# A change to a kernel

A Trainium2 kernel in Tile for eight cores. Each change is traced through the code before it is run; then its result is given, and at the end why.

## The inputs

From the reference program:

~~~python
D_MODEL = 1024
BATCH = 1
SEQ = 512
DEPTH = 2
HEAD_DIM = 64
ROPE_THETA = 10000.0
NORM_EPS = 1e-6
NEG = -1e30
BRANCH_W = D_MODEL // 2
N_BRANCH = 4
NSA_HEADS = BRANCH_W // HEAD_DIM
NSA_KV = 2
NSA_R = NSA_HEADS // NSA_KV
CMP_LEN = 32
CMP_STRIDE = 16
CMP_HIDDEN = 256
SEL_LEN = 64
SEL_TOPK = 16
NSA_WINDOW = 512
SEL_Q_CHUNK = 32
FORCE_BONUS = 1e3
SWA_HEADS = BRANCH_W // HEAD_DIM
SWA_KV = 2
SWA_R = SWA_HEADS // SWA_KV
SWA_WINDOW = 128
Q_BLOCK = 128
CONV_CH = BRANCH_W
CONV_WIDTH = 31
POOL_CH = BRANCH_W
POOL_WINDOWS = (2, 4, 8, 16)
POOL_GROUPS = 4
POOL_GROUP_CH = POOL_CH // POOL_GROUPS
D_FF = ((8 * D_MODEL // 3) + 127) // 128 * 128
FFN_CONV_WIDTH = 3
IN_SIZES = (
    NSA_HEADS * HEAD_DIM,
    3 * 2 * NSA_KV * HEAD_DIM,
    3 * NSA_HEADS,
    SWA_HEADS * HEAD_DIM,
    2 * SWA_KV * HEAD_DIM,
    2 * CONV_CH,
    POOL_CH,
)
IN_COLS = sum(IN_SIZES)
kernel_name = "hybrid_nsa_conformer_pool_swa_block"
_drawn_inputs = setup_float32
def setup_float32(seed: int = 0) -> dict:
    key = jax.random.key(0)
    ks = jax.random.split(key, 24)
    f32 = jnp.float32
    L = DEPTH
    def nrm(k, shape, scale):
        return jax.random.normal(k, shape, f32) * scale
    return {
        "x": nrm(ks[0], (BATCH, SEQ, D_MODEL), 1.0),
        "norm_mix_pre": 1.0 + nrm(ks[1], (L, D_MODEL), 0.05),
        "norm_mix_post": 1.0 + nrm(ks[2], (L, D_MODEL), 0.05),
        "norm_ffn_pre": 1.0 + nrm(ks[3], (L, D_MODEL), 0.05),
        "norm_ffn_post": 1.0 + nrm(ks[4], (L, D_MODEL), 0.05),
        "w_in": nrm(ks[5], (L, D_MODEL, IN_COLS), D_MODEL ** -0.5),
        "nsa_cmp_pos": nrm(ks[6], (L, 2, CMP_LEN, HEAD_DIM), 0.1),
        "nsa_cmp_w1": nrm(ks[7], (L, 2, CMP_LEN * HEAD_DIM, CMP_HIDDEN), (CMP_LEN * HEAD_DIM) ** -0.5),
        "nsa_cmp_w2": nrm(ks[8], (L, 2, CMP_HIDDEN, HEAD_DIM), CMP_HIDDEN ** -0.5),
        "swa_sinks": nrm(ks[9], (L, SWA_HEADS), 0.5),
        "conv_w": nrm(ks[10], (L, CONV_WIDTH, CONV_CH), CONV_WIDTH ** -0.5),
        "conv_b": nrm(ks[11], (L, CONV_CH), 0.01),
        "conv_ln_g": 1.0 + nrm(ks[12], (L, CONV_CH), 0.05),
        "conv_ln_b": nrm(ks[13], (L, CONV_CH), 0.01),
        "pool_w": nrm(ks[14], (L, POOL_GROUPS, POOL_GROUP_CH, POOL_GROUP_CH), POOL_GROUP_CH ** -0.5),
        "pool_scale": 1.0 + nrm(ks[15], (L, POOL_CH), 0.1),
        "w_branch": nrm(ks[16], (L, N_BRANCH, BRANCH_W, D_MODEL), BRANCH_W ** -0.5),
        "w_gate": nrm(ks[17], (L, D_MODEL, N_BRANCH * D_MODEL), D_MODEL ** -0.5),
        "w_o": nrm(ks[18], (L, D_MODEL, D_MODEL), D_MODEL ** -0.5),
        "ffn_w_up": nrm(ks[19], (L, D_MODEL, 2 * D_FF), D_MODEL ** -0.5),
        "ffn_conv_w": nrm(ks[20], (L, FFN_CONV_WIDTH, 2 * D_FF), FFN_CONV_WIDTH ** -0.5),
        "ffn_conv_b": nrm(ks[21], (L, 2 * D_FF), 0.01),
        "ffn_w_down": nrm(ks[22], (L, D_FF, D_MODEL), D_FF ** -0.5),
    }
def setup_float32(seed=0):
    import zlib
    import numpy as np
    out = dict(_drawn_inputs(seed))
    spreads = {}
    factors = {'swa_sinks': 7.055, 'conv_b': 4.637, 'conv_ln_b': 8.0, 'ffn_conv_b': 4.932}
    for name, (base, spread) in spreads.items():
        noise = np.random.default_rng([zlib.crc32(name.encode()), seed]).standard_normal(out[name].shape)
        drawn = base * np.exp(spread * noise) if base else spread * noise
        out[name] = jnp.asarray(drawn.astype(out[name].dtype))
    for name, factor in factors.items():
        out[name] = (out[name] * factor).astype(out[name].dtype)
    return out
def setup_inputs():
    return {k: jnp.asarray(v).astype(jnp.bfloat16) for k, v in setup_float32(0).items()}
~~~

## The kernel

This version passes the check below. Parts that the changes do not touch are left out, as marked.

~~~python
from contextlib import ExitStack
import numpy as np
import ml_dtypes
from concourse import mybir
import concourse.bass as bass
BF = mybir.dt.bfloat16
F32 = mybir.dt.float32
I32 = mybir.dt.int32
AF = mybir.ActivationFunctionType
ALU = mybir.AluOpType
AX = mybir.AxisListType
G8 = [list(range(8))]
# ... lines 13 to 31 left out
def _tables():
# ... lines 33 to 37 left out
    C = np.concatenate([C64, C64], 0)
    S = np.concatenate([S64, S64], 0)
    rope = np.stack([C * 0.125, C, S * 0.125, S], 1)
    ident = np.eye(128)
# ... lines 42 to 51 left out
    ca = np.concatenate([ident, ones], 1)
# ... lines 53 to 72 left out
    for h in range(8):
        gsel[h, :, [h, 8 + h, 16 + h]] = 0.5
# ... lines 75 to 81 stand in the diff
        self.tags = {}
        self.last = 0.0
    def op(self, eng, outs, ins, cost, lat=100.0):
        t = self.clk[eng]
        for a in ins:
            t = max(t, self.ready.get(a.name, 0.0))
        for a in outs:
# ... lines 89 to 100 stand in the diff
class PlannedEngine:
    def __init__(self, eng, key, plan):
        self._eng, self._key, self._plan = eng, key, plan
    def __getattr__(self, name):
# ... lines 105 to 107 left out
        key, plan = self._key, self._plan
        def call(*args, **kw):
            outs = [kw[k] for k in ("out", "accum_out") if kw.get(k) is not None]
            rest = [a for a in args if isinstance(a, bass.AP)]
            if "out" not in kw and rest:
                outs.append(rest.pop(0))
            ins = rest + [v for k, v in kw.items() if isinstance(v, bass.AP) and k not in ("out", "accum_out")]
            n = outs[0].free_size()
            if name == "tensor_reduce" or name == "reduce_sum" or name == "reduce_max":
                n = ins[0].free_size()
            if name == "dma_start":
# ... lines 119 to 125 stand in the diff
                psum = any(a.space == bass.MemoryType.PSUM for a in outs[:1] + ins)
                wide = psum or any(a.dtype == F32 and a.free_size() > 4 for a in outs[:1] + ins)
# ... lines 128 to 133 left out
                plan.op(key, outs, ins, c if key == "DVE" else 2 * c)
            return fn(*args, **kw)
        return call
class Planned:
    def __init__(self, nc, plan):
        self._nc = nc
        self.vector = PlannedEngine(nc.vector, "DVE", plan)
        self.scalar = PlannedEngine(nc.scalar, "ACT", plan)
        self.gpsimd = PlannedEngine(nc.gpsimd, "POOL", plan)
        self.sync = PlannedEngine(nc.sync, "DMA", plan)
    def __getattr__(self, name):
        return getattr(self._nc, name)
def kernel(tc, ins, outs):
    real_nc = tc.nc
    plan = Plan()
# ... lines 149 to 160 left out
    with es:
        cst = es.enter_context(tc.sbuf_pool(name="cst", bufs=1))
        wp = es.enter_context(tc.sbuf_pool(name="wp", bufs=1))
        ap = es.enter_context(tc.sbuf_pool(name="ap", bufs=1))
        hp = es.enter_context(tc.sbuf_pool(name="hp", bufs=2))
        tp = es.enter_context(tc.sbuf_pool(name="tp", bufs=2))
        pp = es.enter_context(tc.psum_pool(name="pp", bufs=1))
        def ps_mm(shape=(128, 256), dt=F32):
            t = pp.tile(list(shape), dt, name="mm", tag="mm", bufs=7)
# ... lines 170 to 182 left out
        W = {}
        held = {}
        def wtile(shape, dt, name, tag=None):
            tag = tag or name
            t = wp.tile(shape, dt, name=name, tag=tag)
            plan.reuse(t, held.get(tag))
            held[tag] = t
            return t
        xf = wtile([128, 4, 1024], BF, name="xf", tag="wu")
        nc.sync.dma_start(out=xf[:, 0:2], in_=ins["x"][0, 0:256, :].rearrange("(i p) d -> p i d", p=128))
        xr = wtile([32, 2, 1024], BF, name="xr", tag="wd")
        ca = cst.tile([128, 256], BF, name="ca")
        nc.sync.dma_start(out=ca[:], in_=ca_d[:, :])
        ident = ca[:, 0:128]
        ones = ca[:, 128:256]
# ... lines 198 to 203 stand in the diff
            g64 = (sp_pid // 4) * 64
# ... lines 205 to 257 stand in the diff
        perm = cb[:, 0:128]
        mdiag = cb[:, 128:256]
        mprev = cb[:, 256:384]
        iddup = cb[:, 384:448]
        prow = cst.tile([16, 2, 128], BF, name="prow")
        nc.gpsimd.dma_start(out=prow[:], in_=ins["nsa_cmp_pos"].rearrange("l o (i a) d -> i (l o) (a d)", a=2))
        nc.gpsimd.dma_start(out=crow[0:31, :, 1], in_=ins["conv_w"].rearrange("l r c -> r l c"))
        nc.gpsimd.dma_start(out=crow[0:30, :, 0], in_=ins["conv_w"][:, 1:31].rearrange("l r c -> r l c"))
        for j, nm in enumerate(("conv_b", "conv_ln_g", "conv_ln_b", "pool_scale")):
            nc.gpsimd.dma_start(out=crow[31 + j:32 + j], in_=ins[nm][:, :].unsqueeze(0).unsqueeze(2).to_broadcast([1, 2, 2, 64]))
        nc.gpsimd.dma_start(out=cb[:], in_=cb_d[:, :])
        rope = cst.tile([128, 4, 512], BF, name="rope")
        nc.gpsimd.dma_start(out=rope[:], in_=rope_d[:, :, :])
        idf = cst.tile([128, 128], F32, name="idf")
        nc.gpsimd.dma_start(out=idf[:], in_=idf_d[:, :])
        cmask = cst.tile([128, 2, 4, 32], F32, name="cmask")
        nc.gpsimd.dma_start(out=cmask[:], in_=cm_d[:, :].rearrange("p (a i n) -> p a i n", a=2, i=4))
        band = cst.tile([128, 3, 128], BF, name="band")
        nc.gpsimd.dma_start(out=band[:], in_=pool_d[:, :].rearrange("(g p) (a t) -> p g a t", p=128, a=3)[:, bass.ds(ac_pid // 2, 1)].squeeze(1))
        gsel = cst.tile([128, 24], F32, name="gsel")
        nc.gpsimd.dma_start(out=gsel[:], in_=gsel_d[:, :].rearrange("(h p) c -> p h c", p=128)[:, bass.ds(ac_pid, 1)].squeeze(1))
        sink = cst.tile([128, 2], BF, name="sink")
# ... lines 280 to 291 left out
        def gvec(kind, l):
            return gn[:, :, 2 * kind + l].unsqueeze(2).to_broadcast([128, 8, 32])
        def newton(v, n, name):
# ... lines 295 to 297 left out
            for _ in range(2):
# ... lines 299 to 303 left out
        def mm(out, lhsT, rhs, start, stop, share=1, **kw):
            n = rhs.free_size() * (4 if rhs.dtype == F32 else 1)
            plan.op("PE", [out], [lhsT, rhs], max(27.0, n / 1.95 / share), 150.0)
            nc.tensor.matmul(out, lhsT=lhsT, rhs=rhs, start=start, stop=stop, **kw)
        def tr(out, in_, idn):
            n = in_.shape[0] * (4 if in_.dtype == F32 else 1)
            plan.op("PE", [out], [in_, idn], max(27.0, n / 1.95), 150.0)
            nc.tensor.transpose(out, in_, idn)
        def sig(name):
            EV[name] = plan.last
        threads = []
        warm = pp.tile([128, 512], F32, name="warm")
        wsrc = cst.tile([128, 512], BF, name="wsrc")
        nc.vector.memset(wsrc[:], 0.5)
        def spawn(prio, gen):
            threads.append([prio, 0.0, None, gen])
        NOW, DEP = 0, 1
        def run():
            while threads:
                best = None
                now = plan.clk["PE"]
# ... lines 325 to 333 left out
                t = best[1]
                gap = best[0][0] - now
                if gap > 600.0:
                    for _ in range(int((gap - 300.0) * 0.75 / 263.0)):
                        nc.tensor.matmul(warm[:], lhsT=ident, rhs=wsrc[:], start=True, stop=True)
                plan.clk["PE"] = best[0][0]
                plan.last = 0.0
                try:
                    y = next(t[3])
                except StopIteration:
                    threads.remove(t)
                    y = None
# ... lines 346 to 352 stand in the diff
                c_.remote_dma_broadcast_einops(dst, src, remote_sem=recv, **kw)
                c_.wait_inc(recv, 16, acquire=[dst])
            t = max(plan.ready.get(src.name, 0.0) + 1000.0, plan.clk["DMA"]) + dst.nbytes() / 360.0
            plan.clk["DMA"] = t
            plan.ready[dst.name] = t + 900.0
            plan.last = max(plan.last, t + 900.0)
# ... lines 359 to 366 left out
        def norm_send(kind, l, h, name, ev):
            x = xT[h]
# ... lines 369 to 371 left out
            nc.vector.tensor_tensor(xg[:], x[:], gvec(kind, l), ALU.mult)
            yield DEP
            rr = rstd_of(sq, EPS)
            hT = tp.tile([128, 8, 32], BF, name="hT")
            nc.vector.tensor_tensor(hT[:], xg[:], rr, ALU.mult)
            hl = hp.tile([128, 8, 8, 32], BF, name=name)
            bcast(hl[:], hT[:], h, repeat="R p k f -> S p k R f")
            hall[name, l, h] = hl
            sig(ev)
        def resid(ps, kind, l, h, eps):
# ... lines 382 to 384 left out
            nc.vector.tensor_tensor(mg[:], ps[:], gvec(kind, l), ALU.mult)
            yield DEP
# ... lines 387 to 389 left out
            nc.vector.tensor_tensor(xT[h][:], xT[h][:], mr[:], ALU.add)
            yield DEP
        hall = {}
        xT = [cst.tile([128, 8, 32], F32, name=f"xT{h}") for h in range(2)]
        sqj = wtile([128, 2, 1024], BF, name="sqj", tag="wb")
        xn = wtile([128, 4, 1024], BF, name="xn", tag="wo")
        def norm_all(h):
# ... lines 397 to 400 left out
            rs = newton(ss, 2, "rs")
            for i in range(2):
                nc.vector.tensor_scalar(xn[:, 2 * h + i], xf[:, 2 * h + i], rs[:, i:i + 1], None, ALU.mult)
            yield DEP
            hl = hp.tile([128, 8, 8, 32], BF, name="hall")
            for i in range(2):
                px = ps_mm([128, 8, 128], BF)
                for k in range(8):
                    tr(px[:, k], xn[:, 2 * h + i, k * 128:(k + 1) * 128], ident)
                nc.vector.tensor_tensor(hl[:].rearrange("p k r t -> p k (r t)")[:, :, i * 128:(i + 1) * 128], px[:],
                                        gn[:, :, 0].unsqueeze(2).to_broadcast([128, 8, 128]), ALU.mult)
                yield NOW
            hall["hall", 0, h] = hl
            sig(f"hall0{h}")
        def load_x():
            yield "c00"
            for h in range(2):
                px = ps_mm([128, 8, 32], BF)
                for k in range(8):
# ... lines 420 to 427 stand in the diff
        lnp = cst.tile([128, 2, 2], F32, name="lnp")
        snk = cst.tile([128, 2, 2], F32, name="snk")
        def consts():
            pc2 = ps_sm([128, 2, 16], BF)
            for l in range(2):
                nc.tensor.transpose(pc2[:, l], prow[:, l], ident[0:16, 0:16])
            nc.vector.tensor_copy(ppos[:], pc2[:])
            pc = ps_sm([128, 2, 36], BF)
            for l in range(2):
                nc.tensor.transpose(pc[:, l, 0:35], crow[:, l].rearrange("r a c -> r (a c)"), ident[0:35, 0:35])
# ... lines 438 to 441 left out
            diag1(0)
        blk2 = cst.tile([128, 2], BF, name="blk2")
# ... lines 444 to 446 left out
        cc = cst.tile([128, 544], BF, name="cc")
        nc.gpsimd.memset(cc[:], 0.0)
        ub = cst.tile([128, 6, 514], BF, name="ub")
# ... lines 450 to 465 left out
        def diag1(l):
            cdiag = wtile([128, 16, 64], BF, name="cdiag", tag="cdiag")
            nc.vector.scalar_tensor_tensor(
                cdiag[:], iddup.unsqueeze(1).to_broadcast([128, 16, 64]), 0.5,
                cpar[:, l, 0:32:2].unsqueeze(2).to_broadcast([128, 16, 64]), ALU.mult, ALU.mult)
            W[l, "cdiag"] = cdiag
        def diag2(l):
            fdiag = wtile([128, 6, 3, 128], BF, name="fdiag", tag="fdiag")
            for t in range(6):
                sz = 128 if t < 4 else 96
                for j in range(3):
                    nc.gpsimd.tensor_scalar(fdiag[0:sz, t, j, 0:sz], ident[0:sz, 0:sz], fpar[0:sz, t, l, j:j + 1], None, ALU.mult)
            W[l, "fdiag"] = fdiag
        def flat(t, k):
            return t[:, k].rearrange("p r t -> p (r t)")
        def M(l, h):
# ... lines 482 to 484 left out
            Wt, w1 = W[l, "W"], W[l, "w1"]
# ... lines 486 to 576 left out
        def C(l, h):
# ... lines 578 to 581 left out
            w2, xal, qs = W[l, "w2"], W[l, h, "xal"], W[l, h, "qs"]
            nc.vector.tensor_copy(hsel[:, :, 16 * h:16 * h + 16], xal[:, bass.ds(dv_g * 4, 4), 4:12].bitcast(BF))
            sig(f"hs{l}{h}")
            yield DEP
            pk = ps_mm([128, 2, 64])
            for ht in range(2):
                mm(pk[0:64, 0, 0:32], w2[:, 0, ht], hsel[:, ht], ht == 0, ht == 1)
            for ht in range(2):
                mm(pk[0:32, 1, :], hsel[:, 2 + ht], w2[:, 1, ht], ht == 0, ht == 1)
            nc.vector.tensor_scalar(kcT[0:64, h], pk[0:64, 0, 0:32], 0.5, None, ALU.mult)
            nc.vector.tensor_scalar(vc[0:32, h], pk[0:32, 1, :], 0.5, None, ALU.mult)
            yield DEP
# ... lines 594 to 600 left out
            nc.vector.tensor_tensor(scm[:], scm[:], cmx[:].unsqueeze(2).to_broadcast([128, 2, 32]), ALU.subtract)
            pcm = tp.tile([128, 2, 32], F32, name="pcm")
            nc.scalar.activation(pcm[:], scm[:], AF.Exp)
            yield DEP
            csum = tp.tile([128, 2], F32, name="csum")
            nc.vector.reduce_sum(csum[:], pcm[:], axis=AX.X)
            pcb = tp.tile([128, 2, 32], BF, name="pcb")
            nc.vector.tensor_tensor(pcb[:], pcm[:], cmask[:, 1, 2 * h:2 * h + 2], ALU.mult)
            yield DEP
            ptc = ps_mm([32, 2, 128], BF)
            for i in range(2):
                tr(ptc[:, i], pcb[:, i], ident)
            nc.vector.tensor_copy(pcT[0:32, h], ptc[:])
            W[l, h, "cmp"] = csum
            sig(f"cmp{l}{h}")
        def A(l, h):
# ... lines 617 to 619 left out
            Wt = W[l, "W"]
            hh = hall["hall", l, h]
# ... lines 622 to 624 left out
            for j in range(2):
                for k in range(8):
                    mm(pqk[:, j], Wt[:, k, j * 128:(j + 1) * 128], flat(hh, k), k == 0, k == 7)
                yield NOW
# ... lines 629 to 632 left out
            W[l, h, "qs"] = qs
            sig(f"q{l}{h}")
            def rope_in(src, n, ti):
                t1 = tp.tile([128, n, 256], BF, name=f"t1{n}")
                nc.vector.tensor_tensor(t1[:], src, rope[:, ti:ti + n, ts], ALU.mult)
                t2 = tp.tile([128, n, 256], BF, name=f"t2{n}")
                nc.vector.tensor_tensor(t2[:], src, rope[:, 2 + ti:2 + ti + n, ts], ALU.mult)
                return t1, t2
            def rope_mm(t1, t2, n):
                pr_ = ps_mm([128, n, 256])
                mm(pr_[:], ident, t1[:], True, False)
                mm(pr_[:], perm, t2[:], False, True)
                return pr_
            rk = rope_in(kwt[:, ts].unsqueeze(1), 1, 1)
            rq = rope_in(qk[:], 2, 0)
            gat = tp.tile([128, 2, 24], F32, name="gat")
            for i2 in range(2):
                i = 2 * h + i2
                pt = ps_mm([128, 344])
                for k in range(8):
                    mm(pt[:], flat(hh, k)[:, i2 * 128:(i2 + 1) * 128], Wt[:, k, 512:856], k == 0, k == 7)
                nc.scalar.activation(vtok[:, i], pt[:, 0:320], AF.Copy)
                nc.scalar.activation(gat[:, i2], pt[:, 320:344], AF.Tanh, scale=0.5)
                yield NOW
                if i2 == 0:
                    pr_ = rope_mm(*rk, 1)
                    nc.scalar.activation(kwr[:, ts], pr_[:, 0], AF.Copy)
                    pr_ = rope_mm(*rq, 2)
                    nc.scalar.activation(qr[:, ts], pr_[:, 0], AF.Copy)
                    nc.scalar.activation(ksr[0:64, ts], pr_[0:64, 1], AF.Copy)
                    nc.vector.tensor_copy(kdr[64:128, ts], pr_[64:128, 1])
            ga = tp.tile([128, 2, 3], F32, name="ga")
            nc.vector.scalar_tensor_tensor(gat[:], gat[:], 1.0, gsel[:].unsqueeze(1).to_broadcast([128, 2, 24]), ALU.add, ALU.mult)
            nc.vector.reduce_sum(ga[:], gat[:].rearrange("p i (b h) -> p i b h", b=3), axis=AX.X)
            sig(f"kv{l}{h}")
            yield DEP
            st = {}
            def scores(i2):
                i = 2 * h + i2
                n = (i + 1) * 128
                qi = slice(i * 128, n)
                sm = tp.tile([128, 4], F32, name="sums")
                nm = tp.tile([128, 2], F32, name="nm")
                P = tp.tile([128, 2, 512], BF, name="P")
                S2 = ps_mm([128, 2, 256]) if h == 0 else None
                for b, kk in enumerate((ksr, kwr)):
                    S = S2[:, b] if h == 0 else ps_mm([128, 512])[:, :]
                    mm(S[:, 0:n], qr[:, qi], kk[:, 0:n], True, False)
                    mm(S[:, i * 128:n], ident, mdiag, False, True)
                    if h:
                        nc.vector.tensor_reduce(nm[:, b:b + 1], S[:, 0:n], axis=AX.X, op=ALU.max, negate=True)
                        nc.scalar.activation(P[:, b, 0:n], S[:, 0:n], AF.Exp, bias=nm[:, b:b + 1], accum_out=sm[:, b:b + 1])
                if h == 0:
                    nc.vector.tensor_reduce(nm[:], S2[:, :, 0:n], axis=AX.X, op=ALU.max, negate=True)
                    for b in range(2):
                        nc.scalar.activation(P[:, b, 0:n], S2[:, b, 0:n], AF.Exp, bias=nm[:, b:b + 1], accum_out=sm[:, b:b + 1])
                nd = 1 if i == 0 else 2
                j0 = i + 1 - nd
                Sd = ps_mm([128, 2, 128])
                mm(Sd[:, 0:nd], qr[:, qi], kdr[:, j0 * 128:n], True, False)
                mm(Sd[:, nd - 1], ident, mdiag, False, nd == 1)
                if nd == 2:
                    mm(Sd[:, 0], ident, mprev, False, True)
                nmi = tp.tile([128, 1], F32, name="nmd")
                nc.vector.tensor_reduce(nmi[:], Sd[:, 0:nd].rearrange("p a b -> p (a b)"), axis=AX.X, op=ALU.max, negate=True)
                nc.vector.tensor_tensor(nmi[:], nmi[:], snk[:, l, 1:2], ALU.min)
                Pd = tp.tile([128, 2, 128], BF, name="Pd")
                nc.scalar.activation(Pd[:, 0:nd], Sd[:, 0:nd], AF.Exp, bias=nmi[:], accum_out=sm[:, 3:4])
                ex = tp.tile([128, 1], F32, name="ex")
                nc.scalar.activation(ex[:], nmi[:], AF.Exp, bias=snk[:, l, 0:1])
                nc.vector.tensor_tensor(sm[:, 3:4], sm[:, 3:4], ex[:], ALU.add)
                st[i2] = (i, nd, j0, sm, P, Pd)
            def transposes(i2):
                i, nd, j0, sm, P, Pd = st[i2]
                PT = ps_mm([128, 2, 4, 128], BF)
                for b in range(2):
                    for j in range(i + 1):
                        tr(PT[:, b, j], P[:, b, j * 128:(j + 1) * 128], ident)
                PTs = tp.tile([128, 2, 4, 128], BF, name="PTs")
                nc.vector.tensor_copy(PTs[:, :, 0:i + 1], PT[:, :, 0:i + 1])
                PTd = ps_mm([128, 2, 128], BF)
                for j in range(nd):
                    tr(PTd[:, j], Pd[:, j], ident)
                PTds = tp.tile([128, 2, 128], BF, name="PTds")
                nc.scalar.activation(PTds[:, 0:nd], PTd[:, 0:nd], AF.Copy)
                st[i2] += (PTs, PTds)
            yad = tp.tile([64, 2, 256], BF, name="yad")
            def values(i2):
                csum = W[l, h, "cmp"]
                i, nd, j0, sm, P, Pd, PTs, PTds = st[i2]
                o = ps_mm([128, 4, 64])
                for b in range(2):
                    for j in range(i + 1):
                        mm(o[:, b], PTs[:, b, j], vtok[:, j, b * 64:(b + 1) * 64], j == 0, j == i)
                for j in range(nd):
                    mm(o[:, 3], PTds[:, j], vtok[:, j0 + j, 128:192], j == 0, j == nd - 1)
                mm(o[:, 2], pcT[:, h, i2], vc[:, h], True, True)
                nc.vector.tensor_copy(sm[:, 2:3], csum[:, i2:i2 + 1])
                cf = tp.tile([128, 4], F32, name="coef")
                nc.vector.reciprocal(cf[:], sm[:])
                nc.vector.tensor_tensor(cf[:, 0:2], cf[:, 0:2], ga[:, i2, 1:3], ALU.mult)
                nc.vector.tensor_tensor(cf[:, 2:3], cf[:, 2:3], ga[:, i2, 0:1], ALU.mult)
                os_ = tp.tile([128, 4, 64], BF, name="os")
                nc.vector.tensor_tensor(os_[:], o[:], cf[:].unsqueeze(2).to_broadcast([128, 4, 64]), ALU.mult)
                st[i2, "os"] = os_
            def outs_t(i2):
                os_ = st[i2, "os"]
                py = ps_mm([64, 2, 128])
                for b in range(3):
                    mm(py[:, 0], os_[:, b], ident, b == 0, b == 2)
                mm(py[:, 1], os_[:, 3], ident, True, True)
                nc.scalar.activation(yad[:, :, i2 * 128:(i2 + 1) * 128], py[:], AF.Copy)
            scores(0)
            yield NOW
# ... lines 747 to 752 left out
                if i:
                    mm(oo, vtok[:, i - 1, 192:320], band[:, 2], False, True)
            pld = tp.tile([128, 256], BF, name="pld")
            nc.scalar.activation(pld[:], pq[:], AF.Copy)
            scores(1)
            pmx = ps_mm([64, 256])
            mm(pmx[:], poolw[:, l], pld[:], True, True)
            nc.vector.tensor_scalar(ybc[:, 1], pmx[:], cpar[0:64, l, 34:35], None, ALU.mult)
            W[l, h, "ybc"] = ybc
            sig(f"pool{l}{h}")
            yield DEP
            transposes(0)
            yield DEP
# ... lines 766 to 768 left out
            yield DEP
            values(1)
            outs_t(0)
            yield DEP
            outs_t(1)
            ad = hp.tile([128, 4, 2, 256], BF, name="ball_ad")
            bcast(ad[:].rearrange("p k n f -> p k (n f)"), yad[:].rearrange("p n f -> p (n f)"), h, repeat="R (p k) f -> S (R p) k f", sizes={"k": 4})
            W[l, h, "ad"] = ad
# ... lines 777 to 782 stand in the diff
            for n2 in ((2, 1), (0, 3)):
                pgt = ps_mm([128, 2, 256])
                for j, n in enumerate(n2):
                    for k in range(8):
                        mm(pgt[:, j], wg[:, k, n], flat(hh, k), k == 0, k == 7)
                    yield NOW
                s0 = 0 if n2[0] == 2 else 2
                nc.scalar.activation(thg[:, s0:s0 + 2], pgt[:], AF.Tanh, scale=0.5)
            W[l, h, "thg"] = thg
            sig(f"thg{l}{h}")
# ... lines 793 to 798 stand in the diff
            pr = []
            for g2, (ns, ev) in enumerate((((2, 1), "bc"), ((0, 3), "ad"))):
                yield f"{ev}{l}{h}"
                ball = W[l, h, ev]
                pu = ps_mm([128, 2, 256])
                for j, n in enumerate(ns):
                    sl = (1 - j) if ev == "bc" else j
                    for k in range(4):
                        mm(pu[:, j], wb[:, n, k], ball[:, k, sl], k == 0, k == 3)
# ... lines 808 to 814 left out
            mloc = hp.tile([128, 8, 32], BF, name="mloc")
            bcast(mloc[:], m2[:].rearrange("p (s f) -> p s f", s=8), h, rearrange="R p S f -> S p R f")
            yield DEP
            wo = W[l, "wo"]
            pmix = ps_mm([128, 8, 32])
# ... lines 820 to 830 stand in the diff
            def up(t):
                sz = 128 if t < 2 else 96
                pu = ps_mm([128, 2, 256])
                for gv in range(2):
                    for k in range(8):
                        mm(pu[0:sz, gv], wu[:, k, gv, t * 128:t * 128 + sz], flat(hh, k), k == 0, k == 7)
                    if gv == 0:
                        yield NOW
# ... lines 839 to 843 left out
            def cv(t):
                sz = 128 if t < 2 else 96
                pv = ps_mm([128, 2, 256])
                for gv in range(2):
                    for j in range(3):
                        mm(pv[0:sz, gv], fdiag[0:sz, 2 * t + gv, j, 0:sz], ub[0:sz, 2 * t + gv, t0 + j:t0 + j + 256], j == 0, j == 2)
                bias = fpar[0:sz, 2 * t, l, 3:4]
                gb = tp.tile([128, 256], BF, name="gb")
                nc.scalar.activation(gb[0:sz], pv[0:sz, 0], AF.Identity, bias=bias)
                g2 = tp.tile([128, 256], BF, name="g2")
                nc.scalar.activation(g2[0:sz], pv[0:sz, 0], AF.Square, bias=bias)
                nc.vector.tensor_scalar(g2[0:sz], g2[0:sz], GA * GB, GA, ALU.mult, ALU.add)
                nc.vector.tensor_tensor(g2[0:sz], g2[0:sz], gb[0:sz], ALU.mult)
                gt = tp.tile([128, 256], BF, name="gt")
                nc.scalar.activation(gt[0:sz], g2[0:sz], AF.Tanh)
                fv = tp.tile([128, 256], BF, name="fv")
                nc.vector.scalar_tensor_tensor(fv[0:sz], pv[0:sz, 1], fpar[0:sz, 2 * t + 1, l, 3:4], gb[0:sz], ALU.add, ALU.mult)
                f = tp.tile([128, 256], BF, name=f"f{t}")
                nc.vector.scalar_tensor_tensor(f[0:sz], gt[0:sz], 1.0, fv[0:sz], ALU.add, ALU.mult)
                fs.append(f)
            yield from up(0)
            yield NOW
            yield from up(1)
            cv(0)
            yield NOW
            yield from up(2)
            sig(f"ub{l}{h}")
# ... lines 871 to 877 stand in the diff
                pd = ps_mm([128, 2, 256])
                for j in range(2):
                    for t in range(3):
                        sz = 128 if t < 2 else 96
                        mm(pd[:, j], wd[0:sz, t, (2 * m + j) * 128:(2 * m + j + 1) * 128], fs[t][0:sz], t == 0, t == 2)
# ... lines 883 to 887 left out
                if m < 3:
                    yield NOW
            rloc = hp.tile([128, 8, 256], BF, name="rloc", tag="rloc")
            bcast(rloc[:], part[:].rearrange("p s m f -> p s (m f)"), h, rearrange="R p S f -> S p R f")
            sig(f"fd{l}{h}")
            yield DEP
            pdn = ps_mm([128, 8, 32])
            for r_ in range(8):
                mm(pdn[:].rearrange("p m t -> p (m t)"), ident, rloc[:, r_], r_ == 0, r_ == 7)
            yield from resid(pdn, 3, l, h, 4 * EPS)
            if l == 0:
                yield from norm_send(0, 1, h, "hall", f"hall1{h}")
            else:
                pxo = ps_mm([128, 2, 128])
                for q in range(4):
                    for k in range(2):
                        tr(pxo[q * 32:(q + 1) * 32, k], xT[h][:, 2 * q + k], idf[:])
                xo = tp.tile([128, 256], BF, name="xo")
                nc.vector.tensor_copy(xo[:], pxo[:].rearrange("p k t -> p (k t)"))
                xall = hp.tile([128, 8, 256], BF, name="xall", tag="rloc")
                bcast(xall[:], xo[:], h, repeat="R p f -> S p R f")
                for q in range(4):
                    nc.sync.dma_start(out=outs[0][0, h * 256:(h + 1) * 256].rearrange("(r t) d -> t r d", t=32)[:, :, q * 256:(q + 1) * 256], in_=xall[q * 32:(q + 1) * 32])
        def params():
            yield "c00"
            pf = ps_mm([128, 6, 2, 4], BF)
            for gv in range(2):
                for t in range(3):
                    sz = 128 if t < 2 else 96
                    for l in range(2):
                        tr(pf[0:sz, 2 * t + gv, l], frow[:, l, gv, t * 128:t * 128 + sz], ident[0:4, 0:4])
            for t in range(6):
                sz = 128 if t < 4 else 96
# ... lines 921 to 949 stand in the diff
~~~

## The check

Each version is built for the chip and then run in the instruction-level simulator with its race detector on. The run must end, and the outputs must be finite and agree with the reference within bounds. A version can fail by a data race, a semaphore race, a deadlock, NaN or inf, wrong values, a read of memory that it has not written, or a refusal by the build. The simulator fills memory that was never written with NaN and refuses most reads of bytes that still belong to an earlier tile. Tile gives a tile its slot at its first write; tiles of one tag take their slots in the order in which the code first writes them, while other ready work may be reordered; a deadlock over slots is found when the kernel is built.

## Change 1, to the kernel above

~~~diff
--- before.py
+++ after.py
@@ -75,7 +75,8 @@
     return rope, ca, cb, cm, pool.reshape(512, 384), gsel.reshape(1024, 24)
 class Plan:
     def __init__(self):
-        self.clk = {"PE": 0.0, "ACT": 0.0, "DVE": 0.0, "POOL": 0.0, "DMA": 0.0}
+        self.busy = 0.0
+        self.clk = {"PE": 0.0, "ACT": 0.0, "DVE": 0.0, "POOL": 0.0, "DMA": 0.0, "SP": 0.0}
         self.ready = {}
         self.used = {}
         self.slots = []
@@ -89,12 +90,27 @@
             t = max(t, self.tags.get(a.name, 0.0))
         f = t + cost
         self.clk[eng] = f
+        if eng == "PE":
+            self.busy += cost
         for a in list(ins) + list(outs):
             self.used[a.name] = max(self.used.get(a.name, 0.0), f + lat)
         for a in outs:
             self.ready[a.name] = max(self.ready.get(a.name, 0.0), f + lat)
         if eng != "PE":
             self.last = max(self.last, f + lat)
+    def dma(self, outs, ins, cost):
+        t = self.clk["SP"]
+        for a in ins:
+            t = max(t, self.ready.get(a.name, 0.0))
+        for a in outs:
+            t = max(t, self.tags.get(a.name, 0.0))
+        self.clk["SP"] = t + 100.0
+        f = max(t + 500.0, self.clk["DMA"]) + cost
+        self.clk["DMA"] = f
+        for a in outs:
+            self.ready[a.name] = max(self.ready.get(a.name, 0.0), f + 1400.0)
+        for a in ins:
+            self.used[a.name] = max(self.used.get(a.name, 0.0), f + 1400.0)
     def reuse(self, new, old):
         if old is not None:
             self.tags[new.name] = self.used.get(old.name, 0.0)
@@ -119,7 +135,7 @@
                 bytes_ = outs[0].nbytes()
                 if ins[0].shape[-1] * 2 < 512:
                     bytes_ *= 2
-                plan.op("DMA", outs, ins, bytes_ / 360.0, 1900.0)
+                plan.dma(outs, ins, bytes_ / 360.0)
             elif key == "ACT":
                 plan.op("ACT", outs, ins, 60.0 + 0.83 * n)
             else:
@@ -198,6 +214,14 @@
         nrows = wtile([8, 1024], BF, name="nrows", tag="cdiag")
         for i, nm in enumerate(("norm_mix_pre", "norm_mix_post", "norm_ffn_pre", "norm_ffn_post")):
             nc.sync.dma_start(out=nrows[2 * i:2 * i + 2, :], in_=ins[nm][:, :])
+        LOAD = 2
+        tick = cst.tile([1, 128], BF, name="tick")
+        tock = cst.tile([1, 128], BF, name="tock")
+        ticks = iter(range(128))
+        def gate():
+            i = next(ticks)
+            nc.vector.memset(tick[:, i:i + 1], 0.0)
+            nc.sync.dma_start(out=tock[:, i:i + 1], in_=tick[:, i:i + 1])
         def load_w1(l):
             w_in = ins["w_in"][l].rearrange("(k p) c -> p k c", p=128)
             Wt = wtile([128, 8, 856], BF, name="W")
@@ -205,53 +229,77 @@
             b128 = (sp_pid // 2) * 128 - (sp_pid // 4) * 256
             def ld(dst, n, off):
                 nc.sync.dma_start(out=Wt[:, :, dst:dst + n], in_=w_in[:, :, off if isinstance(off, slice) else bass.ds(off, n)])
+            W[l, "W"] = Wt
             ld(384, 64, b128 + g64 + 512)
             ld(448, 64, sp_pid * 64 + 2584)
+            yield LOAD
             ld(320, 64, sp_pid * 64 + 2072)
             ld(256, 64, g64 + 1024)
+            yield LOAD
             if l == 0:
                 nc.sync.dma_start(out=xf[:, 2:4], in_=ins["x"][0, 256:512, :].rearrange("(i p) d -> p i d", p=128))
             w1 = wtile([128, 16, 128], BF, name="w1")
-            nc.sync.dma_start(out=w1[:], in_=ins["nsa_cmp_w1"][l, 0].rearrange("(i p) h -> p i h", p=128))
+            W[l, "w1"] = w1
+            w1s = ins["nsa_cmp_w1"][l, 0].rearrange("(i p) h -> p i h", p=128)
+            for j in range(2):
+                nc.sync.dma_start(out=w1[:, 8 * j:8 * j + 8], in_=w1s[:, 8 * j:8 * j + 8])
+                yield LOAD
             ld(0, 64, sp_pid * 64)
             ld(64, 64, sp_pid * 64 + 1304)
+            yield LOAD
             ld(128, 64, g64 + 768)
             ld(192, 64, g64 + 1816)
+            yield LOAD
             w2 = wtile([128, 2, 2, 64], BF, name="w2")
+            W[l, "w2"] = w2
             ld(512, 64, g64 + 896)
             ld(576, 64, g64 + 1152)
+            yield LOAD
             ld(640, 64, g64 + 1944)
             ld(704, 128, (sp_pid // 2) * 128 + 3096)
+            yield LOAD
             ld(832, 24, slice(1280, 1304))
             nc.sync.dma_start(out=w2[:].rearrange("p v t d -> p (v t) d"), in_=ins["nsa_cmp_w2"][l].rearrange("v (t p) d -> p (v t) d", p=128))
             if l == 0:
                 for h in range(2):
                     nc.sync.dma_start(out=xr[:, h], in_=ins["x"][0, bass.ds(sp_pid * 32 + h * 256, 32), :])
-            W[l, "W"], W[l, "w1"], W[l, "w2"] = Wt, w1, w2
         def load_w2(l):
             wg = wtile([128, 8, 4, 128], BF, name="wg")
             src = ins["w_gate"][l].rearrange("(k p) (n d) -> p k n d", p=128, n=4)
+            W[l, "wg"] = wg
             for k in range(8):
                 nc.sync.dma_start(out=wg[:, k], in_=src[:, k, :, bass.ds(sp_pid * 128, 128)])
-            W[l, "wg"] = wg
-        def load_w3(l):
+                if k % 2:
+                    yield LOAD
+        def load_w3a(l):
             wb = wtile([128, 4, 4, 128], BF, name="wb")
             nc.sync.dma_start(out=wb[:], in_=ins["w_branch"][l].rearrange("n (q k) d -> q n k d", k=4))
             wo = wtile([128, 8, 1024], BF, name="wo")
             wos = ins["w_o"][l].rearrange("(k p) d -> p k d", p=128)
             for j in range(8):
+                if j % 2 == 0:
+                    yield LOAD
                 nc.sync.dma_start(out=wo[:, j:j + 1], in_=wos[:, j:j + 1])
+            W[l, "wb"], W[l, "wo"] = wb, wo
+        def load_w3b(l):
             wu = wtile([128, 8, 2, 352], BF, name="wu", tag="wu")
             us = ins["ffn_w_up"][l].rearrange("(k p) c -> p k c", p=128)
             for gv in range(2):
                 for k in range(0, 8, 2):
+                    if k:
+                        yield LOAD
                     nc.sync.dma_start(out=wu[:, k:k + 2, gv], in_=us[:, k:k + 2, bass.ds(sp_pid * 352 + gv * 2816, 352)])
+            W[l, "wu"] = wu
+        def load_w3c(l):
             wd = wtile([128, 3, 1024], BF, name="wd", tag="wd")
             for t in range(3):
                 sz = 128 if t < 2 else 96
+                if t == 1:
+                    yield LOAD
                 nc.sync.dma_start(out=wd[0:sz, t], in_=ins["ffn_w_down"][l, t * 128:t * 128 + sz, :])
-            W[l, "wb"], W[l, "wo"], W[l, "wu"], W[l, "wd"] = wb, wo, wu, wd
-        load_w1(0)
+            W[l, "wd"] = wd
+        for _ in load_w1(0):
+            pass
         cb = cst.tile([128, 448], BF, name="cb")
         crow = cst.tile([35, 2, 2, 64], BF, name="crow")
         nc.vector.memset(crow[:], 0.0)
@@ -346,7 +394,7 @@
                 if isinstance(y, str):
                     t[1], t[2] = 0.0, y
                 else:
-                    t[1], t[2] = (plan.last if y == DEP else 0.0), None
+                    t[1], t[2] = (plan.last if y == DEP else plan.clk["DMA"] - 1600.0 if y == LOAD else 0.0), None
         def bcast(dst, src, h, **kw):
             with tc.collective(replica_groups=G8, shared_outs=[dst], sems=1, stream=f"h{h}") as c_:
                 (recv,) = c_.sems
@@ -420,8 +468,7 @@
                     tr(px[:, k, :], xr[:, h, k * 128:(k + 1) * 128], ident[0:32, 0:32])
                 nc.vector.tensor_copy(xT[h][:], px[:])
                 yield NOW
-            yield "hall01"
-            load_w3(0)
+            sig("xT")
         cpar = cst.tile([128, 2, 35], F32, name="cpar")
         ppos = cst.tile([128, 2, 16], BF, name="ppos")
         fpar = cst.tile([128, 6, 2, 4], F32, name="fpar")
@@ -777,6 +824,7 @@
             sig(f"ad{l}{h}")
         def G(l, h):
             yield f"c{l}{h}"
+            yield f"g{l}"
             wg = W[l, "wg"]
             hh = hall["hall", l, h]
             thg = hp.tile([128, 4, 256], BF, name="thg")
@@ -793,6 +841,7 @@
         def R(l, h):
             yield f"bc{l}{h}"
             yield f"thg{l}{h}"
+            yield f"o{l}"
             wb = W[l, "wb"]
             thg = W[l, h, "thg"]
             m2 = tp.tile([128, 256], BF, name="m2")
@@ -820,11 +869,13 @@
             for m in range(8):
                 for r_ in range(8):
                     mm(pmix[:, m], wo[:, r_, m * 128:(m + 1) * 128], mloc[:, r_], r_ == 0, r_ == 7)
+            sig(f"s3{l}{h}")
             yield from resid(pmix, 1, l, h, 4 * EPS)
             yield from norm_send(2, l, h, "hall2", f"hall2{l}{h}")
             yield f"hall2{l}{h}"
             if h:
                 yield f"ub{l}0"
+            yield f"u{l}"
             wu, fdiag, hh = W[l, "wu"], W[l, "fdiag"], hall["hall2", l, h]
             t0 = 256 * h
             fs = []
@@ -871,7 +922,9 @@
             cv(1)
             yield DEP
             cv(2)
-            yield DEP
+            sig(f"cv{l}{h}")
+            yield DEP
+            yield f"d{l}"
             wd = W[l, "wd"]
             part = tp.tile([128, 8, 8, 32], BF, name="part", bufs=1)
             for m in range(4):
@@ -921,29 +974,65 @@
                 nc.vector.tensor_copy(fpar[0:sz, t], pf[0:sz, t])
             yield DEP
             diag2(0)
-        def layer1():
-            yield "fd00"
-            load_w1(1)
+        def gated(gen):
+            for y in gen:
+                yield y
+                gate()
+        def loads():
+            yield from gated(load_w2(0))
+            sig("g0")
+            yield "xT"
+            yield from gated(load_w3a(0))
+            sig("o0")
+            yield LOAD
+            gate()
+            yield from gated(load_w3b(0))
+            sig("u0")
+            yield LOAD
+            gate()
+            yield from gated(load_w3c(0))
+            sig("d0")
+            yield "ad01"
+            gate()
+            yield from gated(load_w1(1))
+            diag1(1)
+            sig("wA")
+            yield "thg01"
+            yield LOAD
+            gate()
+            yield from gated(load_w2(1))
+            sig("g1")
+            yield "s301"
+            yield LOAD
+            gate()
+            yield from gated(load_w3a(1))
+            sig("o1")
+            yield "cv01"
+            yield LOAD
+            gate()
+            yield from gated(load_w3b(1))
+            diag2(1)
+            sig("u1")
             yield "fd01"
-            load_w2(1)
-            load_w3(1)
-            diag1(1)
-            diag2(1)
-            sig("w1")
-        def late(gen):
-            yield "w1"
+            yield LOAD
+            gate()
+            yield from gated(load_w3c(1))
+            sig("d1")
+        def late(ev, gen):
+            yield ev
             yield from gen
-        load_w2(0)
         ET = mybir.EngineType
-        with tc.manual_schedule(engines={ET.PE, ET.Activation, ET.DVE}):
+        def prio(kind, l, h):
+            return (1 + kind, l, h)
+        with tc.manual_schedule(engines={ET.PE, ET.Activation, ET.DVE, ET.SP}):
             spawn((0, 0), norm_all(0))
             spawn((0, 1), norm_all(1))
             spawn((5, 0), load_x())
             spawn((5, 1), params())
-            spawn((0, 2), layer1())
+            spawn((0, 2), loads())
             for l in range(2):
                 for h in range(2):
                     for kind, fn in enumerate((R, M, C, A, G)):
                         g_ = fn(l, h)
-                        spawn((1 + kind, l, h), late(g_) if l else g_)
+                        spawn(prio(kind, l, h), late("wA", g_) if l and kind in (1, 2, 3) else g_)
             run()
~~~

### Trace

1. The diff, in order.
 - `Plan`: a `busy` counter, an `SP` clock, and a `dma` method. Planner state only.
 - `dma_start` now calls `plan.dma`. This changes estimated times only.
 - `LOAD`, `tick`, `tock`, `gate()`: two new `cst` tiles [1,128] bf16, one DVE memset and one SP DMA per gate.
 - `load_w1`, `load_w2`: become generators; `w1` is loaded in two halves. Tags W, w1, w2, wg.
 - `load_w3` splits into a (wb, wo), b (wu) and c (wd). `load_w1(0)` is drained in place.
 - `run`: a further kind of yield, `LOAD`.
 - `load_x`: the `hall01` wait and `load_w3(0)` go; `sig("xT")` comes.
 - `G` waits g{l}; `R` waits o{l}, u{l}, d{l} and signals s3 and cv.
 - `layer1` becomes `loads`; `late` takes an event; `ET.SP` joins the manual schedule.

2. Planner. `outs` and `ins` in `plan.dma` are the same APs that `plan.op` took, and only `.name` is read. `self.clk["SP"]` is initialised. `plan.clk["DMA"]` is still a float for `bcast`. The lines that choose a thread are left out; the shown lines of `run` read `plan.clk["PE"]`, `plan.last` and, for `LOAD`, `plan.clk["DMA"]`. Estimates alter the emission order, so order-dependent hazards are examined below.

3. Gate count. `range(128)` must not run out, since `next(ticks)` would raise inside a generator. `load_w2` yields at k=1,3,5,7: 4 each, 8 in all. `load_w3a` yields at j=0,2,4,6: 8 in all. `load_w3b` yields for k=2,4,6 under two gv: 6 each, 12 in all. `load_w3c`: 1 each, 2 in all. `load_w1(1)` yields 8 times (two, then two in the w1 loop, then four). Explicit gates: after o0, u0, ad01, thg01, s301, cv01 and fd01, 7. The total is 8+8+12+2+8+7 = 45, so the last index is 44.

4. Gate operands. `nc.vector.memset(tick[:, i:i+1], 0.0)` writes one bf16 at a 2-byte aligned SBUF address, which the Trainium skill's operand alignment rule allows. The DMA then reads exactly those bytes, written one line before under that name. Each `i` is fresh, so no later memset overwrites a column still being read. `tock` is never read, and its 2-byte destinations are disjoint. Space grows by 256 B twice per partition, before padding; the rest of the total cannot be formed.

5. `w1` halves: j=0 covers 0:8, j=1 covers 8:16, the whole of 16. `w1s` has the same i axis, and all rows are written. `wu`: gv 0,1 and k 0,2,4,6 cover the tile. `wd`: t=0,1 with 128 rows and t=2 with 96; the readers use `wd[0:sz, t]`. `wo`: j 0 to 7. `wg`: k 0 to 7. No byte that is read goes unwritten.

6. Is any `W` entry read before it exists? `W[l,"W"]` is now set at the start of `load_w1`, but layer 0 drains the generator before any thread starts, and layer 1's M, C and A sit behind `late("wA", ...)`, signalled after the last load and `diag1(1)`. `R` and `G` (kinds 0, 4) are not late. `G(1,h)` yields c1h and g1 before `wg = W[l, "wg"]`; `R` yields o{l} before `W[l, "wb"]`, u{l} before wu and fdiag (`diag2(1)` precedes `sig("u1")`), d{l} before wd. `diag2(0)` in `params` keeps its place. Each reader is traced after the writes, so Tile adds the waits.

7. Can the events form a cycle? `loads` waits in order on xT, ad01, thg01, s301, cv01, fd01. xT needs c00, which needs layer-0 W and w1. ad01 comes from A(0,1), which needs none of g, o, u, d. thg01 needs g0; s301 needs o0; cv01 needs u0 and ub00; fd01 needs d0. All four come from earlier points of `loads`. Layer 1's R needs o1, u1, d1, each behind layer-0 events only. No cycle.

8. With SP in trace order, can a load stand in SP's queue before something it needs, blocking the engines? A gate DMA waits on a DVE memset traced just before it. Data dependencies point backward in trace order, so only slot releases could point forward. By tag:
 - wg(1): after thg01, where G(0,1) has done its reads; G(0,0) has the better priority.
 - wb, wo(1): after s301, signalled after the `pmix` loop.
 - wu(1): after cv01, after all of `up`. fdiag(1): after `cv(2)`.
 - wd(1): after fd01, after the `part` loop.
 - wd(0) takes xr's slot: xT is signalled after both transposes of xr.
 None of these writes is issued before the shown reads of its half 1.

9. Removed `hall01`: wb(0) takes sqj's slot, wo(0) xn's, wu(0) xf's. Could xT be signalled before norm_all(1) is traced? Its priority is (0,1) and load_x also waits for c00, a result of layer 0's M. Were it late nonetheless, SP would wait for norm_all(1) on PE, ACT and DVE. That work needs `xf[:, 2:4]`, whose DMA was issued in `load_w1(0)` ahead of all gates. SP's wait then ends; no loop forms.

10. The earlier start of layer 1: M(1,0) used to wait for fd01, now for ad01 plus hall10. Shared buffers (kcT, vtok, pcT, hsel) must have all layer-0 reads traced first. `values(1)` of A(0,1) precedes ad01, and hall10 ends R(0,0), which needed ad00. C(0,1) signalled cmp01 before `values(1)` could use `csum`. `ub` for layer 1 waits u1, behind cv01. `part` has bufs=1: R(1,0) waits d1, behind fd01.

11. `cdiag` and `cc`: `diag1(1)` is now behind ad01, no longer behind fd01. Its DVE write needs M(0,1)'s convolution reads to be released. ad01 does not by name imply bc01. A(0,1) emits the pool product half way, then several DEP stages before ad01, and `load_w1(1)` adds eight LOAD yields before `diag1(1)`; M's priority 2 is better than A's 4. M's deciding lines are left out, so this order is likely but not proved. If it failed, DVE would wait on a PE read behind it.

12. PSUM: `mm` has 7 slots beside `warm`. More threads now overlap, with R(0,1) beside M, A, G of layer 1. The shown threads hold one tile each across a yield (`pqk`, `pgt`, `pu`), so seven held at once is remote. `hp` pairs: hall(1,0) replaces hall(0,0), and thg(1,0) replaces thg(0,0), both already consumed by R(0,0)'s chain. These hold.

13. Weighing: coverage, gates, events and tags all close on printed lines. The riskiest access is `diag1(1)` writing cdiag behind ad01 alone, closed on the printed lines only by M's priority and the eight load stages before it. A remaining fault would be a deadlock. The forecast is that the version passes.

Verdict before the run: it passes the check (chance of passing: 73 in 100).

### Result

The version deadlocked.

~~~text
concourse.bass_interp.DeadlockException: Deadlock detected!
Tile sums_1021 (needed by I-1028, InstActivation from kernel.py::151) is waiting for a slot of tag 'sums' (without tag= or offset=, a tile's tag is its name) of pool 'tp' (bufs=2); all of that tag's slots are held by sums_786, sums_984.
Tile mm_1079 (needed by I-1080, InstMatmult from kernel.py::355) is waiting for a slot of tag 'mm' (without tag= or offset=, a tile's tag is its name) of pool 'pp' (bufs=7); all of that tag's slots are held by mm_1024, mm_1029, mm_1034, mm_1046, mm_1056, mm_1071, mm_747.
If the tiles on a line above must be live at the same time, raise bufs= for their tag or give some of them another tag.
Core 0, ins I-1033, InstActivation from kernel.py::151 deadlocked waiting for instruction I-1028, InstActivation from kernel.py::151 to start in instruction I-1033
Core 0, ins I-1042, InstActivation from kernel.py::151 deadlocked waiting for instruction I-1033, InstActivation from kernel.py::151 to start in instruction I-1042
Core 0, ins I-1053, InstTensorReduce from kernel.py::151 deadlocke
~~~

## Trying a fix

`sums_1021` is the `sm` tile of a `scores` call with h = 1: `mm_1024`, `mm_1029`, `mm_1034` match `S`, `S`, `Sd`, and I-1028, I-1033, I-1042 the three `Exp`. `mm_1046` fits `pmx`, so the call is `scores(1)` and `sums_984` its `scores(0)`. `sums_786` is likely `scores(1)` of A(0,0), whose `values(1)` was not yet traced. The fixed ACT order then puts I-1028 before the reciprocal that frees its slot. The `mm` line follows, its readers queued behind I-1028; `mm_747` is likely a suspended G's. The message is cut after I-1053. Moving `dma_start` to `plan.dma` and the new yields changed the interleaving that alone kept two `sums` enough. A repair must order half 1 behind half 0; more buffers would cover only this tag. On the printed lines `cdiag` rests on estimates likewise, and `bc01` would order M(0,1)'s reads before it.

~~~diff
--- before.py
+++ after.py
@@ -790,4 +790,6 @@
                 mm(py[:, 1], os_[:, 3], ident, True, True)
                 nc.scalar.activation(yad[:, :, i2 * 128:(i2 + 1) * 128], py[:], AF.Copy)
+            if h:
+                yield f"val{l}0"
             scores(0)
             yield NOW
@@ -819,4 +821,5 @@
             yield DEP
             outs_t(1)
+            sig(f"val{l}{h}")
             ad = hp.tile([128, 4, 2, 256], BF, name="ball_ad")
             bcast(ad[:].rearrange("p k n f -> p k (n f)"), yad[:].rearrange("p n f -> p (n f)"), h, repeat="R (p k) f -> S (R p) k f", sizes={"k": 4})
@@ -994,4 +997,5 @@
             sig("d0")
             yield "ad01"
+            yield "bc01"
             gate()
             yield from gated(load_w1(1))
~~~

At most the two `sums` of one half are now live, and `P`, `PTs`, `os` are bounded likewise; A(1,0) already stands behind `ad01`. A(l,0) needs nothing from half 1 in the printed lines, so the new event should close no cycle, and no `mm` tile is held at the wait. `bc01` is an event that R already awaits. The risk is that the shifted order exposes a similar fault in left-out lines or in the seven `mm` slots. Passing is more likely than not. Chance of passing: 66 in 100.

The patched version was refused by the build.

~~~text
(Matmult: I-3474)Source Kernel "test_kernel:timed_kernel"File "kernel.py",line 359 [INTERNAL_ERROR] [NCC_IBIR151] PSUM partition on transpose matrix multiplication outputs must be 0, got partition 32 instead! - Please open a support ticket at https:/issues/new. You may also be able to obtain more information using the 'XLA_IR_DEBUG' and 'XLA_HLO_DEBUG' environment variables.
~~~

### A second try, on top of the first

The first fault no longer shows: the simulator's deadlock message is gone, and a build refusal now shows that no step of the trace foresaw. I-3474 is a transpose from line 359 whose output starts at PSUM partition 32. The printed calls of `tr` all write from partition 0, except the `pxo` loop: its q = 1 writes `pxo[32:64, k]`, and q = 2 and 3 start at 64 and 96. So it is likely the refused one, though the change left its lines alone, and the printed code does not show why the given kernel passed with them. One repair is to produce the same values without transpose mode. A plain matmul of `xT[h][:, 2 * q + k]` against `idf` gives them, as `outs_t` does with `ident`; by the Trainium skill's TensorE page such an output may start at 32j.

~~~diff
--- before.py
+++ after.py
@@ -958,5 +958,5 @@
                 for q in range(4):
                     for k in range(2):
-                        tr(pxo[q * 32:(q + 1) * 32, k], xT[h][:, 2 * q + k], idf[:])
+                        mm(pxo[q * 32:(q + 1) * 32, k], xT[h][:, 2 * q + k], idf[:], True, True)
                 xo = tp.tile([128, 256], BF, name="xo")
                 nc.vector.tensor_copy(xo[:], pxo[:].rearrange("p k t -> p (k t)"))
~~~

All eight outputs of each half become ordinary matmuls of 32 rows, to which a rule on transpose outputs should not apply. The product with the identity keeps the values, each write starts its own group, and neither group accumulates, so clearing bits in the shared bank loses nothing. The slot count stays. The risks are a refusal of a float32 matmul at these partitions, a left-out transpose being the refused one, and a race the build stop still hides. Chance of passing: 62 in 100.

The patched version passed the check.

The runs confirm both repairs together; the `bc01` line was never tested alone, and the patched version was not run on a chip. "A repair must order half 1 behind half 0" is false: more `bufs` would also give slots. "the three `Exp`" leaves out the one into `ex`. "The fixed ACT order then puts I-1028 before the reciprocal" skips a step: the reciprocal is a DVE instruction. It stands behind the DVE add of `ex` in the same `scores(1)`, and that add waits for an `Exp` that ACT holds behind I-1028. "The simulator's deadlock message" is wrong as well: that deadlock was found while the kernel was built. The event after `outs_t(1)` gives up overlap that `sums` could allow. `part`, with one buffer, still leans on priority between the two R threads.

## Why change 1 failed

A tile's first write waits for a slot of its tag, and a held slot comes free only after the last access to the tile that holds it. On engines held to trace order, that reader must not stand behind the write that needs the slot, either on its own engine or through anything it waits for. Tracing the reader first ensures this. In `scores`, `sm` stays live across yields until `reciprocal(cf[:], sm[:])` in `values`, so one A needs both slots. Before the change only the planner's timing kept the two halves from needing three.

The second fault has its own rule, as the message words it: the PSUM output of the refused transpose must start at partition 0. The output of a plain matmul may start at a multiple of 32 when it has 32 partitions, as here.

On a chip. The build stops while the instructions are being ordered, so no program exists and nothing reaches a chip.

The trace in hindsight. Step 2 found that new estimates "alter the emission order" and promised to examine order-dependent hazards, but no step counted A's `tp` tags; the only `tp` tag counted against its buffers was `part`, in step 10. Step 8 stated the right principle, that only slot releases could point forward, and there applied it only to tags of the weight pool. Step 12 called seven `mm` tiles held at once remote, and the message lists seven, most of them kept by readers queued behind I-1028 and not across a yield. Its "The shown threads hold one tile each across a yield" looked only at `mm`, while `scores` keeps `sm`, `P` and `Pd` through `st[i2]`.

The printed code shows `tp` with `bufs=2`, two `sums` per A, and A(l,0) and A(l,1) spawned as separate threads. That was enough to see that no printed event kept the count at two. The opening lines of A are left out; that they hold no such event is shown only by the deadlock, since the change left them alone. That the bad order would occur could not be computed in full.

Step 11's doubt about `cdiag` is not what either message reports. The patched version closes it with `bc01`, but no run shows that it was a fault. Step 13's riskiest access was misplaced, and its claim that tags "all close on printed lines" is false for `sums`. Its "A remaining fault would be a deadlock" holds for the first fault and not for the refused transpose.

The refused transpose stands in lines that the change left alone, so the diff gave no reason to look there. Why the given kernel passed with them stays open on the printed code.

To carry over. When a change retimes a planner that orders coroutine threads on manually scheduled engines, count for each tag the tiles that two interleaved threads keep across yields, against `bufs`, SBUF tags as well as PSUM.
